# A change to a kernel

A Trainium2 kernel in Tile. Each change is traced through the code before it is run; then its result is given, and at the end why.

## The inputs

From the reference program:

~~~python
D_MODEL = 1024
BATCH = 1
SEQ = 256
DEPTH = 2
D_MIX = D_MODEL
SSD_INNER = D_MODEL // 2
SSD_HEAD_DIM = 64
SSD_HEADS = SSD_INNER // SSD_HEAD_DIM
SSD_GROUPS = 2
SSD_HEADS_PER_GROUP = SSD_HEADS // SSD_GROUPS
SSD_STATE = 64
SSD_CONV = 4
SSD_CHUNK = 128
SSD_CONV_DIM = SSD_INNER + 2 * SSD_GROUPS * SSD_STATE
DT_MIN = 0.001
DT_MAX = 0.1
MLA_HEADS = 4
MLA_Q_RANK = D_MODEL // 4
MLA_KV_RANK = D_MODEL // 8
MLA_NOPE = 64
MLA_ROPE = 32
MLA_V = 64
MLA_OUT = MLA_HEADS * MLA_V
MLA_SCALE = (MLA_NOPE + MLA_ROPE) ** -0.5
MLA_Q_BLOCK = 128
ROPE_THETA = 10000.0
GM_GROUPS = 4
GM_GROUP_DIM = 64
GM_WIDTH = GM_GROUPS * GM_GROUP_DIM
GM_CHUNK = 128
IN_SIZES = (SSD_INNER, SSD_INNER, SSD_GROUPS * SSD_STATE, SSD_GROUPS * SSD_STATE, SSD_HEADS,
            MLA_Q_RANK, MLA_KV_RANK, MLA_ROPE, GM_WIDTH, GM_WIDTH)
D_IN = sum(IN_SIZES)
D_FF = 2816
N_EXPERTS = 8
TOP_K = 2
DN_ALPHA = (2 * DEPTH) ** 0.25
DN_BETA = (8 * DEPTH) ** -0.25
LN_EPS = 1e-5
RMS_EPS = 1e-6
def setup_inputs(seed=0):
    out = dict(first_inputs(seed))
    for name, value in second_inputs(seed + 1).items():
        if name != "x":
            out[name + "_2"] = value
    return out
def setup_inputs(seed=0):
    import zlib
    import numpy as np
    out = dict(_drawn_inputs(seed))
    spreads = {}
    factors = {'ssd_conv_b': 3.813,
     'ssd_d': 4.956,
     'ssd_norm_w': 4.964,
     'mla_q_norm': 8.0,
     'mla_kv_norm': 8.0,
     'gm_ln_g': 8.0,
     'gm_ln_b': 8.0,
     'b_mod_2': 3.017,
     'norm_mix_2': 8.0,
     'moba_q_norm_2': 8.0,
     'moba_k_norm_2': 8.0,
     'moba_out_norm_2': 8.0,
     'diff_q_norm_2': 8.0,
     'diff_k_norm_2': 8.0,
     'diff_lambda_2': 4.617,
     'diff_subln_2': 8.0,
     'norm_ffn_2': 7.094}
    for name, (base, spread) in spreads.items():
        noise = np.random.default_rng([zlib.crc32(name.encode()), seed]).standard_normal(out[name].shape)
        drawn = base * np.exp(spread * noise) if base else spread * noise
        out[name] = __import__('jax').numpy.asarray(drawn.astype(out[name].dtype))
    for name, factor in factors.items():
        out[name] = (out[name] * factor).astype(out[name].dtype)
    return out
~~~

## The kernel

This version passes the check below. Parts that the changes do not touch are left out, as marked.

~~~python
import math
from contextlib import ExitStack, contextmanager
import numpy as np
import concourse.bass as bass
import concourse.tile as tile
from concourse import mybir
from concourse._compat import with_exitstack
F32 = mybir.dt.float32
F32R = mybir.dt.float32r
BF16 = mybir.dt.bfloat16
I32 = mybir.dt.int32
ACT = mybir.ActivationFunctionType
ALU = mybir.AluOpType
AX = mybir.AxisListType
PSUM = bass.MemoryType.PSUM
D = 1024
KD = 8
T = 256
FF = 2816
NE = 8
EPS_LN = 1e-5
EPS = 1e-6
ALPHA = (2 * 2) ** 0.25
MLA_SCALE = 96 ** -0.5
NEG = -1.0e30
C_ID, C_LE, C_LT, C_NEG, C_RT, C_COS, C_SIN, C_INV, C_IOTA, C_TIE, C_END = np.cumsum(
# ... lines 27 to 49 left out
class _Net:
    def __init__(self, ctx, tc, a, out):
        self.tc, self.nc, self.a, self.out = tc, tc.nc, a, out
        self.pools = {}
        self.ctx = ctx
        for name, bufs in (("const", 1), ("raw", 5), ("hi", 5), ("lo", 5), ("x", 3), ("h", 1),
                           ("t", 32), ("macc", 1), ("gate", 2), ("col", 10)):
            self.pools[name] = ctx.enter_context(tc.tile_pool(name=name, bufs=bufs))
        self.pp = ctx.enter_context(tc.tile_pool(name="ps", bufs=4, space=PSUM))
        self.pa = ctx.enter_context(tc.tile_pool(name="pa", bufs=4, space=PSUM))
        self.n = 0
    def tl(self, pool, shape, dt=F32, tag=None, bufs=None):
        self.n += 1
        kw = {} if bufs is None else {"bufs": bufs}
        return self.pools[pool].tile(shape, dt, name=f"{pool}{self.n}", tag=tag or pool, **kw)
    def sc(self, shape, dt=F32):
        b = int(np.prod(shape[1:])) * (2 if dt == BF16 else 4)
        pool = "t" if b <= 128 else "sh" if b <= 512 else "s1" if b <= 1088 else "s2" if b <= 2048 else "s4" if b <= 4096 else "s8"
        return self.tl(pool, shape, dt)
    @contextmanager
    def phase(self, **sizes):
        saved = dict(self.pools)
        with ExitStack() as st:
            for name, bufs in sizes.items():
                self.pools[name] = st.enter_context(self.tc.tile_pool(name=name, bufs=bufs))
            yield
        self.pools = saved
    def ps(self, shape=(128, 512), dt=F32):
        self.n += 1
        return self.pp.tile(list(shape), dt, name=f"ps{self.n}", tag="ps")
    def acc(self):
        self.n += 1
        return self.pa.tile([128, 512], F32, name=f"pa{self.n}", tag="pa")
    def raw(self, src):
        k, n = src.shape[1], src.shape[2]
        t = self.tl("raw", [128, 2048])
        v = t[:, :k * n].rearrange("p (k n) -> p k n", k=k)
        self.nc.sync.dma_start(out=v, in_=src)
        return v
    def split(self, v):
        k, n = v.shape[1], v.shape[2]
        H, L = [], []
        for z in range(0, k, k // 2):
            m = k // 2
            h = self.tl("hi", [128, 1024], F32R)[:, :m * n].rearrange("p (k n) -> p k n", k=m)
            l = self.tl("lo", [128, 1024], F32R)[:, :m * n].rearrange("p (k n) -> p k n", k=m)
            self.nc.scalar.copy(h, v[:, z:z + m])
            self.nc.vector.tensor_tensor(l, v[:, z:z + m], h.bitcast(F32), ALU.subtract)
            H += [h[:, j] for j in range(m)]
            L += [l[:, j] for j in range(m)]
        return H, L
    def wcol(self, w, c0, n=256):
        return self.split(self.raw(w.rearrange("(k p) n -> p k n", p=128)[:, :, c0:c0 + n]))
    def wrow(self, w, r0):
        return self.split(self.raw(w.rearrange("(k p) n -> p k n", p=128)[:, r0:r0 + 2, :]))
    def mm3(self, out, a, b, start, stop):
        mm = self.nc.tensor.matmul
        mm(out, lhsT=a[0], rhs=b[0], start=start, stop=False)
        mm(out, lhsT=a[0], rhs=b[1], start=False, stop=False)
        mm(out, lhsT=a[1], rhs=b[0], start=False, stop=stop)
    def mm(self, out, lhsT, rhs, start=True, stop=True):
        self.nc.tensor.matmul(out, lhsT=lhsT, rhs=rhs, start=start, stop=stop)
    def tr(self, out, in_):
        p = in_.shape[0]
        self.nc.tensor.transpose(out, in_, self.ident[:p, :p])
    def rsqrt(self, v, n):
        V = self.nc.vector
# ... lines 117 to 120 left out
        for _ in range(3):
# ... lines 122 to 127 left out
            y2 = self.sc([128, n])
            V.scalar_tensor_tensor(y2, u, 1.5, y, ALU.subtract, ALU.mult)
            y = y2
        return y
    def evac_split(self, ps, hi, lo, A=None, B=None, f32=None):
        S, V = self.nc.scalar, self.nc.vector
        if A is None:
            S.copy(hi, ps)
            V.tensor_tensor(lo, ps, hi.bitcast(F32), ALU.subtract)
            return
        if B is None:
            for j in range(2):
                S.activation(hi[:, j], ps[:, j], ACT.Copy, scale=A[j])
                V.scalar_tensor_tensor(lo[:, j], ps[:, j], A[j], hi[:, j].bitcast(F32), ALU.mult, ALU.subtract)
            return
        f = f32 if f32 is not None else self.sc([128, 2, ps.shape[2]])
        S.activation(f[:, 0], ps[:, 0], ACT.Identity, bias=B[0], scale=A[0])
        V.tensor_scalar(f[:, 1], ps[:, 1], A[1], B[1], ALU.mult, ALU.add)
        S.copy(hi, f)
        V.tensor_tensor(lo, f, hi.bitcast(F32), ALU.subtract)
    def mod_src(self, key):
        l, s, name = key
        a = self.a
        j = {"shift": 0, "scale": 1, "gate": 2}[name]
        if l < 2:
            return a["ada_w"][l, s], a["ada_b"][l, s], j, 0
        return a["w_mod_2"][l - 2], a["b_mod_2"][l - 2], 3 * s + j, KD
    def mod_start(self, keys):
        self.modq = [k for k in keys if self.wanted is None or k in self.wanted]
        self.modpos = 0
    def fill(self, n):
        nc = self.nc
        V = nc.vector
        for _ in range(n):
            if not self.modq:
                return
            key = self.modq[0]
# ... lines 165 to 202 left out
                    V.scalar_tensor_tensor(c, p[:, 0:KD], 1.0 if name == "scale" else 0.0, bc, ALU.add, ALU.add)
                    self.mods[key] = c
    def mod(self, l, s, name):
        assert (l, s, name) in self.mods, (l, s, name)
        return self.mods[(l, s, name)]
    def setup(self):
        nc, a = self.nc, self.a
        S, V = nc.scalar, nc.vector
        cr = self.tl("const", [16, 128], tag="cr")
        S.dma_start(out=cr[0:8], in_=a["c"].rearrange("b (k p) -> (b k) p", p=128))
        S.dma_start(out=cr[8:16], in_=a["c_2"].rearrange("b (k p) -> (b k) p", p=128))
# ... lines 214 to 231 left out
        def stack(tag, names, eng):
            r = self.sc([128, 128])
            q = 0
            for name in names:
                ap = a[name]
                n = int(np.prod(ap.shape)) // 128
                lead = " ".join("abc"[:len(ap.shape) - 1])
                eng.dma_start(out=r[q:q + n], in_=ap.rearrange(f"{lead} (k p) -> ({lead} k) p", p=128))
                self.off[name] = q
                q += n
            return r, q
        def columns(tag, r, q):
            p = self.ps()
            self.tr(p[:, 0:q], r[:q])
            c = self.tl("const", [128, q], tag=tag)
            V.tensor_copy(c, p[:, 0:q])
            return c
# ... lines 249 to 267 left out
        self.maskb = self.tl("const", [128, 384], BF16, tag="maskb")
# ... lines 269 to 280 left out
    def lam_init(l):
        return 0.8 - 0.6 * math.exp(-0.3 * l)
    def c1(self, name, row):
        q = self.off[name] + row * KD
        return self.col1[:, q:q + KD]
    def rows(self, ap, n):
        t = self.sc([128, n])
        self.nc.gpsimd.dma_start(out=t, in_=ap.partition_broadcast(128))
        return t
    def load_x(self, src):
        x = self.tl("x", [128, 2, D])
        v = src.rearrange("(t p) d -> t p d", p=128)
        for t in range(2):
            self.nc.sync.dma_start(out=x[:, t], in_=v[t])
        return x
    def layer_norm(self, xr):
        V = self.nc.vector
        xn = self.tl("x", [128, 2, D])
# ... lines 299 to 309 left out
    def rms_rows(self, x):
        S, V = self.nc.scalar, self.nc.vector
        xn = self.tl("x", [128, 2, D])
        for t in range(2):
            ss = self.sc([128, 1])
            S.activation(xn[:, t], x[:, t], ACT.Square, accum_out=ss)
            v = self.sc([128, 1])
            V.tensor_scalar(v, ss, 1.0 / D, EPS, ALU.mult, ALU.add)
            r = self.rsqrt(v, 1)
            V.tensor_scalar(xn[:, t], x[:, t], r, None, ALU.mult)
        return xn
    def affine(self, xn, g, b):
        V = self.nc.vector
        x = self.tl("x", [128, 2, D])
        gb = self.tl("raw", [128, 2048])
        for r, row in enumerate((g, b)):
            self.nc.sync.dma_start(out=gb[:, r * D:(r + 1) * D], in_=row.partition_broadcast(128))
        for t in range(2):
            V.tensor_tensor(x[:, t], xn[:, t], gb[:, 0:D], ALU.mult)
            V.tensor_tensor(x[:, t], x[:, t], gb[:, D:], ALU.add)
        return x
    def make_h(self, xn, A, B, keep=False):
        hi = self.tl("h", [128, KD, T], F32R, tag="hh")
        lo = self.tl("h", [128, KD, T], F32R, tag="hl")
        f32 = self.tl("s8", [128, KD, T], tag="xeh", bufs=1) if keep else None
        for q in range(4):
            p = self.ps((128, 2, T))
            for t in range(2):
                for j in range(2):
                    k = 2 * q + j
                    self.tr(p[:, j, t * 128:(t + 1) * 128], xn[:, t, k * 128:(k + 1) * 128])
            s = slice(2 * q, 2 * q + 2)
            self.evac_split(p, hi[:, s], lo[:, s], [A[:, 2 * q + j:2 * q + j + 1] for j in range(2)],
                            [B[:, 2 * q + j:2 * q + j + 1] for j in range(2)], None if f32 is None else f32[:, s])
        return (hi, lo, f32) if keep else (hi, lo)
    def ab(self, l, s, g=None, b=None):
        V = self.nc.vector
        sc, sh = self.mod(l, s, "scale"), self.mod(l, s, "shift")
        if g is None:
            return sc, sh
        A = self.tl("col", [128, KD])
        V.tensor_tensor(A, sc, g, ALU.mult)
        if b is None:
            return A, sh
        B = self.tl("col", [128, KD])
        V.tensor_tensor(B, sc, b, ALU.mult)
        V.tensor_tensor(B, B, sh, ALU.add)
        return A, B
    def resid_ln(self, get, x, gate):
        V = self.nc.vector
        xr = self.tl("x", [128, 2, D])
        for t in range(2):
            for h in range(2):
                s = slice(h * 512, (h + 1) * 512)
                V.tensor_tensor(xr[:, t, s], get(t, h), gate[:, s], ALU.mult)
            V.scalar_tensor_tensor(xr[:, t], x[:, t], ALPHA, xr[:, t], ALU.mult, ALU.add)
        return self.layer_norm(xr)
    def resid(self, get, x, gate):
        V = self.nc.vector
        xr = self.tl("x", [128, 2, D])
        for t in range(2):
            for h in range(2):
                s = slice(h * 512, (h + 1) * 512)
                V.tensor_tensor(xr[:, t, s], get(t, h), gate[:, s], ALU.mult)
            V.tensor_tensor(xr[:, t], x[:, t], xr[:, t], ALU.add)
        return xr
    def proj_nat(self, h, w, c0):
        W = self.wcol(w, c0)
        p = self.ps((128, 2, 256))
        for t in range(2):
            for k in range(KD):
                s = slice(t * 128, (t + 1) * 128)
                self.mm3(p[:, t], (h[0][:, k, s], h[1][:, k, s]), (W[0][k], W[1][k]), k == 0, k == KD - 1)
        return p
    def proj_tr(self, h, W, j, out):
        for k in range(KD):
            s = slice(j * 128, (j + 1) * 128)
            self.mm3(out, (W[0][k][:, s], W[1][k][:, s]), (h[0][:, k], h[1][:, k]), k == 0, k == KD - 1)
    def down(self, accs, blocks):
        mm = self.nc.tensor.matmul
        for t in range(2):
            s = slice(t * 128, (t + 1) * 128)
            for y, W, start, stop in blocks:
                for ia, ib in ((0, 0), (0, 1), (1, 0)):
                    for h in range(2):
                        mm(accs[t][h], lhsT=y[ia][:, s], rhs=W[ib][:, h * 512:(h + 1) * 512],
                           start=start and ia == 0 and ib == 0, stop=stop and ia == 1)
    def ffn(self, h, w1, w3, w2, fill):
        nc = self.nc
        S, V = nc.scalar, nc.vector
        accs = [[self.acc() for _ in range(2)] for _ in range(2)]
        nstep = FF // 256
        pend = []
        def flush():
            g, W, i = pend.pop(0)
            self.down(accs, [((g[0][:, j], g[1][:, j]), (W[0][j], W[1][j]), i == 0 and j == 0, i == nstep - 1 and j == 1)
                             for j in range(2)])
        for i in range(nstep):
            pss = []
            for w in (w1, w3):
                W = self.wcol(w, i * 256)
                p = self.ps((128, 2, T))
                for j in range(2):
                    self.proj_tr(h, W, j, p[:, j])
                pss.append(p)
            W2 = self.wrow(w2, 2 * i)
            sa = self.sc([128, 2, T])
            S.activation(sa, pss[0], ACT.Silu)
            g = self.sc([128, 2, T])
            V.tensor_tensor(g, sa, pss[1], ALU.mult)
            gh, gl = self.sc([128, 2, T], F32R), self.sc([128, 2, T], F32R)
            S.copy(gh, g)
            V.tensor_tensor(gl, g, gh.bitcast(F32), ALU.subtract)
            pend.append(((gh, gl), W2, i))
            if len(pend) > 1:
                flush()
            self.fill(fill)
        flush()
        return lambda t, hh: accs[t][hh]
    def mixer(self, l, h, fill):
        nc, a = self.nc, self.a
        S, V, G = nc.scalar, nc.vector, nc.gpsimd
# ... lines 432 to 437 left out
        src = a["mla_w_qb"][l].rearrange("(k p) (h e) -> p k h e", p=128, h=4)
# ... lines 439 to 442 left out
        G.dma_start(out=wkv, in_=a["mla_w_kvb"][l].rearrange("p (h e) -> p h e", h=4))
        ws = self.sc([128, 4, 128])
        G.dma_start(out=ws, in_=a["gm_w_s"][l].rearrange("g t s -> t g s"))
# ... lines 446 to 457 left out
        for gi in range(3):
            W = self.wcol(w, 512 + 256 * gi)
# ... lines 460 to 496 left out
        ax, e, d, s, s2, pl, mx, dt = (sm() for _ in range(8))
        V.scalar_tensor_tensor(ax, dtx, -1.0, dtx, ALU.mult, ALU.max)
        S.activation(e, ax, ACT.Exp, scale=-1.0)
# ... lines 500 to 541 left out
        st = self.sc([128, 512])
# ... lines 543 to 634 left out
        of = self.sc([128, 2, T])
# ... lines 636 to 640 left out
        for hd in range(4):
# ... lines 642 to 644 left out
            PT = self.probs_T(P)
# ... lines 646 to 709 left out
        for i, (r0, y) in enumerate(parts):
            W = self.wrow(wo, r0)
# ... lines 712 to 714 left out
    def scores(self, qT, kT):
        p = self.acc()
        self.mm(p[:, 0:384], self.identb, self.maskb, True, False)
        self.mm(p[:, 0:128], qT[:, 0:128], kT[:, 0:128], False, False)
        self.mm(p[:, 128:384], qT[:, 128:256], kT[:, 0:256], False, True)
        return p
    def softmax(self, p, scale, scol, sm):
        S, V = self.nc.scalar, self.nc.vector
# ... lines 723 to 725 left out
        nb = self.sc([128, 2])
        if scol is None:
            V.tensor_scalar(nb, m, -scale, None, ALU.mult)
        else:
            V.scalar_tensor_tensor(nb, m, -1.0, scol, ALU.mult, ALU.mult)
        P = self.tl("P", [128, 384])
        for t, s in ((0, slice(0, 128)), (1, slice(128, 384))):
            S.activation(P[:, s], p[:, s], ACT.Exp, bias=nb[:, t:t + 1],
                         scale=scale if scol is None else scol[:, t:t + 1], accum_out=sm[:, t:t + 1])
        return P
    def probs_T(self, P):
        p = self.ps()
        for b in range(3):
            self.tr(p[:, b * 128:(b + 1) * 128], P[:, b * 128:(b + 1) * 128])
        PT = self.tl("P", [128, 384])
        self.nc.scalar.copy(PT, p[:, 0:384])
        return PT
    def moe(self, xn, A, B, hf, fill):
        nc, a = self.nc, self.a
        S, V, G = nc.scalar, nc.vector, nc.gpsimd
        wr = self.sc([128, KD, NE])
        G.dma_start(out=wr, in_=a["moe_router"][0].rearrange("(k p) e -> p k e", p=128))
        p = self.ps()
        for t in range(2):
            for k in range(KD):
                self.mm(p[:, t * 8:t * 8 + 8], hf[:, k, t * 128:(t + 1) * 128], wr[:, k], k == 0, k == KD - 1)
        L = self.sc([128, 2, NE])
        V.tensor_copy(L, p[:, 0:16].rearrange("p (t e) -> p t e", t=2))
        La = L[:, :, :, None].to_broadcast([128, 2, NE, NE])
        Lb = L[:, :, None, :].to_broadcast([128, 2, NE, NE])
        gt, eq = self.sc([128, 2, NE, NE]), self.sc([128, 2, NE, NE])
        V.tensor_tensor(gt, Lb, La, ALU.is_gt)
        V.tensor_tensor(eq, Lb, La, ALU.is_equal)
        tie = self.tie.rearrange("p (e f) -> p e f", e=NE)[:, None].to_broadcast([128, 2, NE, NE])
        V.tensor_tensor(eq, eq, tie, ALU.mult)
        V.tensor_tensor(gt, gt, eq, ALU.add)
        sel = self.sc([128, 2, NE])
        V.reduce_sum(sel, gt, axis=AX.X)
        V.tensor_scalar(sel, sel, 1.5, None, ALU.is_lt)
        m = self.sc([128, 2])
        V.reduce_max(m, L, axis=AX.X)
        gate = self.sc([128, 2, NE])
        V.tensor_tensor(gate, L, m.unsqueeze(2).to_broadcast([128, 2, NE]), ALU.subtract)
        S.activation(gate, gate, ACT.Exp)
        V.tensor_tensor(gate, gate, sel, ALU.mult)
        V.reduce_sum(m, gate, axis=AX.X)
        V.reciprocal(m, m)
        V.tensor_tensor(gate, gate, m.unsqueeze(2).to_broadcast([128, 2, NE]), ALU.mult)
        p = self.ps()
        self.mm(p[:, 0:8], self.tri_lt, sel[:, 0])
        self.mm(p[:, 8:16], self.ones, sel[:, 0], True, False)
        self.mm(p[:, 8:16], self.tri_lt, sel[:, 1], False, True)
        pos = self.sc([128, 2, NE])
        V.scalar_tensor_tensor(pos, p[:, 0:16].rearrange("p (t e) -> p t e", t=2), 1.0, sel, ALU.add, ALU.mult)
        V.tensor_scalar(pos, pos, -1.0, None, ALU.add)
        xh = self.tl("x", [128, 2, D], F32R)
        xl = self.tl("h", [128, 2, D], F32R, tag="hl")
        S.copy(xh, xn)
        V.tensor_tensor(xl, xn, xh.bitcast(F32), ALU.subtract)
        ysum = self.tl("h", [128, 2, D], tag="hh")
        G.memset(ysum, 0.0)
        self.experts(0, pos, gate, xh, xl, A, B, ysum)
        p = self.ps()
        for t in range(2):
            self.mm(p[:, 0:8], self.ones, sel[:, t], t == 0, t == 1)
        cnt = self.sc([128, 1])
        V.reduce_max(cnt, p[:, 0:8], axis=AX.X)
        ci = self.sc([128, 1], I32)
        V.tensor_copy(ci, cnt)
        most = nc.values_load(ci[0:1, 0:1], min_val=0, max_val=T)
        with self.tc.If(most > 128):
            self.experts(128, pos, gate, xh, xl, A, B, ysum)
        return ysum
    def expert_in(self, base, es, pos, gate, xh, xl, A, B):
        S, V = self.nc.scalar, self.nc.vector
        P = self.sc([128, 2, 2, 128], F32R)
        for i, e in enumerate(es):
            for t in range(2):
                V.tensor_scalar(P[:, t, i], self.iota, float(base), pos[:, t, e:e + 1], ALU.add, ALU.is_equal)
        xT = []
        hi = self.tl("s8", [128, KD, 2, 128], F32R, tag="xeh", bufs=1)
        lo = self.tl("s8", [128, KD, 2, 128], F32R, tag="xel", bufs=1)
        for q in range(4):
            p = self.ps((128, 2, 256))
            for j in range(2):
                k = 2 * q + j
                for t in range(2):
                    for i, x in enumerate((xh, xl)):
                        self.mm(p[:, j], x[:, t, k * 128:(k + 1) * 128], P[:, t].rearrange("p i s -> p (i s)"),
                                t == 0 and i == 0, t == 1 and i == 1)
            s = slice(2 * q, 2 * q + 2)
            f3 = lambda ap: ap.rearrange("p k i s -> p k (i s)")
            self.evac_split(p, f3(hi[:, s]), f3(lo[:, s]), [A[:, 2 * q + j:2 * q + j + 1] for j in range(2)],
                            [B[:, 2 * q + j:2 * q + j + 1] for j in range(2)])
        PT, gs = [], []
        for i, e in enumerate(es):
            p = self.ps()
            for t in range(2):
                self.tr(p[:, t * 128:(t + 1) * 128], P[:, t, i].bitcast(F32))
            pt = self.sc([128, T], F32R)
            S.copy(pt, p[:, 0:T])
            PT.append(pt)
            p = self.ps()
            for t in range(2):
                self.mm(p[:, 0:1], P[:, t, i].bitcast(F32), gate[:, t, e:e + 1], t == 0, t == 1)
            g = self.sc([128, 1])
            V.tensor_copy(g, p[:, 0:1])
            gs.append(g)
        return hi, lo, PT, gs
    def experts(self, base, pos, gate, xh, xl, A, B, ysum):
        nc, a = self.nc, self.a
        S, V = nc.scalar, nc.vector
        pre = {}
        w1, w3, w2 = (a[n][0] for n in ("moe_w1", "moe_w3", "moe_w2"))
        blocks = [(f, min(512, FF - f)) for f in range(0, FF, 512)]
        for e in range(NE):
            if e % 2 == 0:
                pre = self.expert_in(base, (e, e + 1), pos, gate, xh, xl, A, B)
            hi, lo, PT, gs = pre
            i = e % 2
            ya = [self.acc() for _ in range(2)]
            pend = []
            def flush():
                g, Ws, f0, n = pend.pop(0)
                for b in range(n // 128):
                    k = f0 // 128 + b
                    W = Ws[b // 2]
                    for ia, ib in ((0, 0), (0, 1), (1, 0)):
                        for h in range(2):
                            nc.tensor.matmul(ya[h], lhsT=g[ia][:, b], rhs=W[ib][b % 2][:, h * 512:(h + 1) * 512],
                                             start=k == 0 and ia == 0 and ib == 0, stop=k == FF // 128 - 1 and ia == 1)
            for f0, n in blocks:
                pss = []
                for w in (w1[e], w3[e]):
                    p = self.ps()
                    wv = w.rearrange("(k p) n -> p k n", p=128)
                    kk = 2048 // n
                    for k0 in range(0, KD, kk):
                        W = self.split(self.raw(wv[:, k0:k0 + kk, f0:f0 + n]))
                        for k in range(k0, k0 + kk):
                            self.mm3(p[:, 0:n], (hi[:, k, i], lo[:, k, i]), (W[0][k - k0], W[1][k - k0]), k == 0, k == KD - 1)
                    pss.append(p)
                W2 = [self.wrow(w2[e], f0 // 128 + 2 * b) for b in range(n // 256)]
                sa = self.sc([128, 512])
                S.activation(sa[:, 0:n], pss[0][:, 0:n], ACT.Silu)
                g = self.sc([128, 512])
                V.tensor_tensor(g[:, 0:n], sa[:, 0:n], pss[1][:, 0:n], ALU.mult)
                p = self.ps((128, 4, 128))
                nb = n // 128
                for b in range(nb):
                    self.tr(p[:, b], g[:, b * 128:(b + 1) * 128])
                gh, gl = self.sc([128, 4, 128], F32R), self.sc([128, 4, 128], F32R)
                S.copy(gh[:, 0:nb], p[:, 0:nb])
                V.tensor_tensor(gl[:, 0:nb], p[:, 0:nb], gh[:, 0:nb].bitcast(F32), ALU.subtract)
                pend.append(((gh, gl), W2, f0, n))
                if len(pend) > 1:
                    flush()
            flush()
            yh, yl = self.sc([128, 2, 512], F32R), self.sc([128, 2, 512], F32R)
            for h in range(2):
                S.activation(yh[:, h], ya[h], ACT.Copy, scale=gs[i])
                V.scalar_tensor_tensor(yl[:, h], ya[h], gs[i], yh[:, h].bitcast(F32), ALU.mult, ALU.subtract)
            for t in range(2):
                for h in range(2):
                    p = self.acc()
                    s = slice(t * 128, (t + 1) * 128)
                    self.mm(p, PT[i][:, s], yh[:, h], True, False)
                    self.mm(p, PT[i][:, s], yl[:, h], False, True)
                    q = slice(h * 512, (h + 1) * 512)
                    V.tensor_tensor(ysum[:, t, q], p, ysum[:, t, q], ALU.add)
    def rope_setup(self):
        nc, a = self.nc, self.a
        S, V, G = nc.scalar, nc.vector, nc.gpsimd
        pi = self.sc([128, 2], I32)
        G.dma_start(out=pi, in_=a["positions_2"].rearrange("b (t p) -> p (b t)", p=128))
        pf = self.sc([128, 2])
        V.tensor_copy(pf, pi)
        inv = self.cst_inv
        sm = lambda: self.sc([128, 2, 8])
        ang = sm()
        for t in range(2):
            V.tensor_scalar(ang[:, t], inv, pf[:, t:t + 1], None, ALU.mult)
        MAGIC = 1.5 * 2.0 ** 23
        two_pi = 2 * math.pi
        def rnd(dst, src, unit):
            V.tensor_scalar(dst, src, 1.0 / unit, MAGIC, ALU.mult, ALU.add)
            V.tensor_scalar(dst, dst, MAGIC, None, ALU.subtract)
        def sub_round(x):
            n = sm()
            V.tensor_scalar(n, x, MAGIC, MAGIC, ALU.add, ALU.subtract)
            V.tensor_tensor(x, x, n, ALU.subtract)
# ... lines 917 to 957 left out
    def attn2(self, l, h, fill):
        nc, a = self.nc, self.a
        S, V, G = nc.scalar, nc.vector, nc.gpsimd
# ... lines 961 to 1033 left out
        def attend(u, qkT, v, scol):
# ... lines 1035 to 1042 left out
            for hd in range(4):
                if moba:
                    PT = self.probs_T(Ps[hd])
                    vs = slice(hd * 64, (hd + 1) * 64)
                else:
# ... lines 1048 to 1056 left out
                    PT = self.probs_T(P0)
# ... lines 1058 to 1078 left out
            for j in range(2):
                for t in range(2):
                    self.tr(p[:, j, t * 128:(t + 1) * 128], on[:, t, j * 128:(j + 1) * 128])
            yh, yl = (self.tl("y", [128, 2, T], F32R) for _ in range(2))
            gcol = cc("moba_out_norm_2" if moba else "diff_subln_2")
            self.evac_split(p, yh, yl, [gcol, gcol])
            return yh, yl
        us = [project(0)]
        ys = []
        for u in range(4):
            if u < 3:
                us.append(project(u + 1))
            ys.append(attend(u, *us[u]))
            self.fill(fill)
        accs = [[self.acc() for _ in range(2)] for _ in range(2)]
        for u, y in enumerate(ys):
            W = self.wrow(wo, 2 * u)
            self.down(accs, [((y[0][:, j], y[1][:, j]), (W[0][j], W[1][j]), u == 0 and j == 0, u == 3 and j == 1)
                             for j in range(2)])
        return lambda t, hh: accs[t][hh]
    def run(self, first=0, last=8, x_in=None):
        a, nc = self.a, self.nc
        FFN = dict(s2=12, mraw=4)
        MIX = dict(sh=5, s1=9, s2=18, P=4, mraw=2)
        MOE = dict(s8=1, sh=4, s1=2, s2=6, s4=2)
        ATT = dict(sh=5, s1=3, s2=13, P=4, y=8, mraw=2)
        SC, SH, GA = "scale", "shift", "gate"
        plan = {
            0: [(0, 0, SC), (0, 0, SH)],
            1: [(0, 0, GA), (0, 1, SC), (0, 1, SH)],
# ... lines 1109 to 1115 left out
        self.wanted = None
        if (first, last) != (0, 8):
            self.wanted = {((s - 1) // 2, (s - 1) % 2, n) for s in range(max(first, 1), last + 1) for n in (SC, SH, GA)}
            pre = [k for s in range(max(first, 1)) for k in plan.get(s, [])]
            plan = dict(plan)
            plan[0] = pre
        self.modq = []
        with self.phase(sh=12, s1=1, s2=3, mraw=8):
            self.early = True
            setup = self.setup()
            next(setup)
            self.mod_start(plan[0])
            x = self.load_x(x_in if x_in is not None else a["x"])
            xn, g, b, x_rows = x, None, None, None
            if first == 0:
                xn = self.layer_norm(x)
            self.fill(1000)
            for _ in setup:
                pass
            if first == 0:
                g, b = self.c1("ln0_g", 0), self.c1("ln0_b", 0)
                x_rows = (a["ln0_g"], a["ln0_b"])
            self.rope_setup()
            self.early = False
        for s in range(max(first, 1), min(last, 4) + 1):
            l, i = (s - 1) // 2, (s - 1) % 2
            with self.phase(**(MIX if i == 0 else FFN if l == 0 else MOE)):
                A, B = self.ab(l, i, g, b)
                h = self.make_h(xn, A, B, keep=s == 4)
                if x_rows is not None:
                    x = self.affine(xn, *x_rows)
                self.mod_start(plan.get(s, []))
                if i == 0:
                    get = self.mixer(l, h, 2)
                elif l == 0:
                    get = self.ffn(h, a["ffn_w1"][0], a["ffn_w3"][0], a["ffn_w2"][0], 5)
                else:
                    ysum = self.moe(xn, A, B, h[2], ())
                    get = lambda t, hh: ysum[:, t, hh * 512:(hh + 1) * 512]
                xn = self.resid_ln(get, x, self.mod(l, i, "gate"))
                g, b = self.c1("post_ln_g", s - 1), self.c1("post_ln_b", s - 1)
                x_rows = (a["post_ln_g"][l, i], a["post_ln_b"][l, i])
        if first < 5:
            x = self.affine(xn, *x_rows)
        for s in range(max(first, 5), last + 1):
            l, i = (s - 5) // 2, (s - 5) % 2
            with self.phase(**(FFN if i else ATT)):
                A, B = self.ab(2 + l, i, self.c1("norm_ffn_2" if i else "norm_mix_2", l))
                xn = self.rms_rows(x)
                h = self.make_h(xn, A, B)
                self.mod_start(plan.get(s, []))
                if i == 0:
                    get = self.attn2(l, h, 8)
                else:
                    get = self.ffn(h, a["w_gate_2"][l], a["w_up_2"][l], a["w_down_2"][l], 3)
                x = self.resid(get, x, self.mod(2 + l, i, "gate"))
        v = self.out.rearrange("(t p) d -> t p d", p=128)
        for t in range(2):
            nc.sync.dma_start(out=v[t], in_=x[:, t])
@with_exitstack
def kernel_body(ctx: ExitStack, tc: tile.TileContext, a: dict, out: bass.AP):
    _Net(ctx, tc, a, out).run()
_INS = [
# ... lines 1179 to 1185 left out
def kernel(**inputs):
# ... lines 1187 to 1191 left out
    aps = {
        name[3:-5]: nc.dram_tensor(name, v.shape, mybir.dt.from_np(v.dtype), kind="ExternalInput").ap()
# ... lines 1194 to 1196 left out
    out = nc.dram_tensor("out_0_dram", (1, T, D), F32, kind="ExternalOutput").ap()
# ... lines 1198 to 1202 left out
~~~

## The check

Each version is built for the chip and then run in the instruction-level simulator with its race detector on. The run must end, and the outputs must be finite and agree with the reference within bounds. A version can fail by a data race, a semaphore race, a deadlock, NaN or inf, wrong values, a read of memory that it has not written, or a refusal by the build. The simulator fills memory that was never written with NaN and refuses most reads of bytes that still belong to an earlier tile. Tile gives a tile its slot at its first write; tiles of one tag take their slots in the order in which the code first writes them, while other ready work may be reordered; a deadlock over slots is found when the kernel is built. The race detector takes semaphore waits and drains, with what follows from them, as order. Queue order serves between TensorE's matmuls and transposes, except in the row-tile case below; on another engine it does not order a compute instruction's write after an earlier compute instruction's read, whatever the distance. It also counts as data races, when nothing orders them, two engines on one PSUM bank and 32-partition quadrant, reads included; two matmuls from different row tiles of one tiling mode into one bank and quadrant; and two Pool instructions in which different Q7 cores both read or both write the same 16 partitions, the cores being counted from each operand's start partition. A wait on an engine's compute instruction covers its earlier compute instructions. Most reads of SBUF or PSUM bytes last written under another tensor's name are refused, padding included.

## Change 1, to the kernel above

~~~diff
--- before.py
+++ after.py
@@ -55,8 +55,6 @@
         for name, bufs in (("const", 1), ("raw", 5), ("hi", 5), ("lo", 5), ("x", 3), ("h", 1),
                            ("t", 32), ("macc", 1), ("gate", 2), ("col", 10)):
             self.pools[name] = ctx.enter_context(tc.tile_pool(name=name, bufs=bufs))
-        self.pp = ctx.enter_context(tc.tile_pool(name="ps", bufs=4, space=PSUM))
-        self.pa = ctx.enter_context(tc.tile_pool(name="pa", bufs=4, space=PSUM))
         self.n = 0
     def tl(self, pool, shape, dt=F32, tag=None, bufs=None):
         self.n += 1
@@ -71,15 +69,19 @@
         saved = dict(self.pools)
         with ExitStack() as st:
             for name, bufs in sizes.items():
-                self.pools[name] = st.enter_context(self.tc.tile_pool(name=name, bufs=bufs))
+                kw = {"space": PSUM} if name in ("pp", "pa", "ya") else {}
+                self.pools[name] = st.enter_context(self.tc.tile_pool(name=name, bufs=bufs, **kw))
             yield
         self.pools = saved
     def ps(self, shape=(128, 512), dt=F32):
         self.n += 1
-        return self.pp.tile(list(shape), dt, name=f"ps{self.n}", tag="ps")
+        return self.pools["pp"].tile(list(shape), dt, name=f"ps{self.n}", tag="pp")
     def acc(self):
         self.n += 1
-        return self.pa.tile([128, 512], F32, name=f"pa{self.n}", tag="pa")
+        return self.pools["pa"].tile([128, 512], F32, name=f"pa{self.n}", tag="pa")
+    def ya(self):
+        self.n += 1
+        return self.pools["ya"].tile([128, 512], F32, name=f"ya{self.n}", tag="ya")
     def raw(self, src):
         k, n = src.shape[1], src.shape[2]
         t = self.tl("raw", [128, 2048])
@@ -129,7 +131,7 @@
             V.scalar_tensor_tensor(y2, u, 1.5, y, ALU.subtract, ALU.mult)
             y = y2
         return y
-    def evac_split(self, ps, hi, lo, A=None, B=None, f32=None):
+    def evac_split(self, ps, hi, lo, A=None, B=None):
         S, V = self.nc.scalar, self.nc.vector
         if A is None:
             S.copy(hi, ps)
@@ -140,7 +142,7 @@
                 S.activation(hi[:, j], ps[:, j], ACT.Copy, scale=A[j])
                 V.scalar_tensor_tensor(lo[:, j], ps[:, j], A[j], hi[:, j].bitcast(F32), ALU.mult, ALU.subtract)
             return
-        f = f32 if f32 is not None else self.sc([128, 2, ps.shape[2]])
+        f = self.sc([128, 2, ps.shape[2]])
         S.activation(f[:, 0], ps[:, 0], ACT.Identity, bias=B[0], scale=A[0])
         V.tensor_scalar(f[:, 1], ps[:, 1], A[1], B[1], ALU.mult, ALU.add)
         S.copy(hi, f)
@@ -328,10 +330,22 @@
             V.tensor_tensor(x[:, t], xn[:, t], gb[:, 0:D], ALU.mult)
             V.tensor_tensor(x[:, t], x[:, t], gb[:, D:], ALU.add)
         return x
-    def make_h(self, xn, A, B, keep=False):
+    def make_hf(self, xn, A, B):
+        S, V = self.nc.scalar, self.nc.vector
+        f = self.tl("h", [128, KD, T], tag="hh")
+        for q in range(4):
+            p = self.ps((128, 2, T))
+            for t in range(2):
+                for j in range(2):
+                    k = 2 * q + j
+                    self.tr(p[:, j, t * 128:(t + 1) * 128], xn[:, t, k * 128:(k + 1) * 128])
+            k = 2 * q
+            S.activation(f[:, k], p[:, 0], ACT.Identity, bias=B[:, k:k + 1], scale=A[:, k:k + 1])
+            V.tensor_scalar(f[:, k + 1], p[:, 1], A[:, k + 1:k + 2], B[:, k + 1:k + 2], ALU.mult, ALU.add)
+        return f
+    def make_h(self, xn, A, B):
         hi = self.tl("h", [128, KD, T], F32R, tag="hh")
         lo = self.tl("h", [128, KD, T], F32R, tag="hl")
-        f32 = self.tl("s8", [128, KD, T], tag="xeh", bufs=1) if keep else None
         for q in range(4):
             p = self.ps((128, 2, T))
             for t in range(2):
@@ -340,8 +354,8 @@
                     self.tr(p[:, j, t * 128:(t + 1) * 128], xn[:, t, k * 128:(k + 1) * 128])
             s = slice(2 * q, 2 * q + 2)
             self.evac_split(p, hi[:, s], lo[:, s], [A[:, 2 * q + j:2 * q + j + 1] for j in range(2)],
-                            [B[:, 2 * q + j:2 * q + j + 1] for j in range(2)], None if f32 is None else f32[:, s])
-        return (hi, lo, f32) if keep else (hi, lo)
+                            [B[:, 2 * q + j:2 * q + j + 1] for j in range(2)])
+        return hi, lo
     def ab(self, l, s, g=None, b=None):
         V = self.nc.vector
         sc, sh = self.mod(l, s, "scale"), self.mod(l, s, "shift")
@@ -740,7 +754,7 @@
         PT = self.tl("P", [128, 384])
         self.nc.scalar.copy(PT, p[:, 0:384])
         return PT
-    def moe(self, xn, A, B, hf, fill):
+    def route(self, xn, hf):
         nc, a = self.nc, self.a
         S, V, G = nc.scalar, nc.vector, nc.gpsimd
         wr = self.sc([128, KD, NE])
@@ -782,9 +796,11 @@
         xl = self.tl("h", [128, 2, D], F32R, tag="hl")
         S.copy(xh, xn)
         V.tensor_tensor(xl, xn, xh.bitcast(F32), ALU.subtract)
-        ysum = self.tl("h", [128, 2, D], tag="hh")
-        G.memset(ysum, 0.0)
-        self.experts(0, pos, gate, xh, xl, A, B, ysum)
+        ysum = [[self.acc() for _ in range(2)] for _ in range(2)]
+        for t in range(2):
+            for h in range(2):
+                for q in range(2):
+                    self.mm(ysum[t][h][:, q * 256:(q + 1) * 256], self.maskb[:, 128:256], self.maskb[:, 128:384], True, False)
         p = self.ps()
         for t in range(2):
             self.mm(p[:, 0:8], self.ones, sel[:, t], t == 0, t == 1)
@@ -792,19 +808,44 @@
         V.reduce_max(cnt, p[:, 0:8], axis=AX.X)
         ci = self.sc([128, 1], I32)
         V.tensor_copy(ci, cnt)
-        most = nc.values_load(ci[0:1, 0:1], min_val=0, max_val=T)
+        return pos, gate, xh, xl, ysum, ci
+    def moe_over(self, st, A, B, MOE):
+        pos, gate, xh, xl, ysum, ci = st
+        most = self.nc.values_load(ci[0:1, 0:1], min_val=0, max_val=T)
         with self.tc.If(most > 128):
-            self.experts(128, pos, gate, xh, xl, A, B, ysum)
-        return ysum
+            with self.phase(**MOE):
+                self.experts(128, pos, gate, xh, xl, A, B, ysum, self.granules(), False)
+    def granules(self):
+        a = self.a
+        w1, w3, w2 = (a[n][0] for n in ("moe_w1", "moe_w3", "moe_w2"))
+        order = []
+        for e in range(NE):
+            prev = None
+            for f0 in [*range(0, FF, 512), FF]:
+                n = min(512, FF - f0)
+                if n:
+                    kk = 2048 // n
+                    for w in (w1[e], w3[e]):
+                        wv = w.rearrange("(k p) n -> p k n", p=128)
+                        order += [wv[:, k0:k0 + kk, f0:f0 + n] for k0 in range(0, KD, kk)]
+                if prev is not None:
+                    wv = w2[e].rearrange("(k p) n -> p k n", p=128)
+                    order += [wv[:, k:k + 2] for k in range(prev // 128, f0 // 128, 2)]
+                prev = f0
+        return order
     def expert_in(self, base, es, pos, gate, xh, xl, A, B):
         S, V = self.nc.scalar, self.nc.vector
         P = self.sc([128, 2, 2, 128], F32R)
         for i, e in enumerate(es):
             for t in range(2):
                 V.tensor_scalar(P[:, t, i], self.iota, float(base), pos[:, t, e:e + 1], ALU.add, ALU.is_equal)
-        xT = []
-        hi = self.tl("s8", [128, KD, 2, 128], F32R, tag="xeh", bufs=1)
-        lo = self.tl("s8", [128, KD, 2, 128], F32R, tag="xel", bufs=1)
+        if es[0] % 4 == 0:
+            hi, lo = (self.tl("xe", [128, KD, 2, 128], F32R, tag=t) for t in ("xeh", "xel"))
+        else:
+            hi, lo = self.tl("h", [128, KD, 2, 128], F32R, tag="hh"), self.tl("x", [128, KD, 2, 128], F32R)
+        PT, gs = [], []
+        yield hi, lo, PT, gs
+        f3 = lambda ap: ap.rearrange("p k i s -> p k (i s)")
         for q in range(4):
             p = self.ps((128, 2, 256))
             for j in range(2):
@@ -814,62 +855,75 @@
                         self.mm(p[:, j], x[:, t, k * 128:(k + 1) * 128], P[:, t].rearrange("p i s -> p (i s)"),
                                 t == 0 and i == 0, t == 1 and i == 1)
             s = slice(2 * q, 2 * q + 2)
-            f3 = lambda ap: ap.rearrange("p k i s -> p k (i s)")
-            self.evac_split(p, f3(hi[:, s]), f3(lo[:, s]), [A[:, 2 * q + j:2 * q + j + 1] for j in range(2)],
-                            [B[:, 2 * q + j:2 * q + j + 1] for j in range(2)])
-        PT, gs = [], []
+            f = self.sc([128, 2, 256])
+            for j in range(2):
+                c = slice(2 * q + j, 2 * q + j + 1)
+                S.activation(f[:, j], p[:, j], ACT.Identity, bias=B[:, c], scale=A[:, c])
+            S.copy(f3(hi[:, s]), f)
+            V.tensor_tensor(f3(lo[:, s]), f, f3(hi[:, s]).bitcast(F32), ALU.subtract)
+            yield
         for i, e in enumerate(es):
             p = self.ps()
             for t in range(2):
                 self.tr(p[:, t * 128:(t + 1) * 128], P[:, t, i].bitcast(F32))
+                self.mm(p[:, 256:257], P[:, t, i].bitcast(F32), gate[:, t, e:e + 1], t == 0, t == 1)
             pt = self.sc([128, T], F32R)
             S.copy(pt, p[:, 0:T])
             PT.append(pt)
-            p = self.ps()
-            for t in range(2):
-                self.mm(p[:, 0:1], P[:, t, i].bitcast(F32), gate[:, t, e:e + 1], t == 0, t == 1)
             g = self.sc([128, 1])
-            V.tensor_copy(g, p[:, 0:1])
+            V.tensor_copy(g, p[:, 256:257])
             gs.append(g)
-        return hi, lo, PT, gs
-    def experts(self, base, pos, gate, xh, xl, A, B, ysum):
-        nc, a = self.nc, self.a
+            yield
+    def experts(self, base, pos, gate, xh, xl, A, B, ysum, order, last, ready=()):
+        nc = self.nc
         S, V = nc.scalar, nc.vector
-        pre = {}
-        w1, w3, w2 = (a[n][0] for n in ("moe_w1", "moe_w3", "moe_w2"))
+        mm = nc.tensor.matmul
+        order = list(order)
+        ready = list(ready)
+        def weights():
+            src = order.pop(0)
+            if ready:
+                return ready.pop(0)()
+            return self.split(self.raw(src))
         blocks = [(f, min(512, FF - f)) for f in range(0, FF, 512)]
+        new = lambda e: self.expert_in(base, (e, e + 1), pos, gate, xh, xl, A, B)
+        nxt = new(0)
         for e in range(NE):
-            if e % 2 == 0:
-                pre = self.expert_in(base, (e, e + 1), pos, gate, xh, xl, A, B)
-            hi, lo, PT, gs = pre
             i = e % 2
-            ya = [self.acc() for _ in range(2)]
-            pend = []
-            def flush():
-                g, Ws, f0, n = pend.pop(0)
-                for b in range(n // 128):
-                    k = f0 // 128 + b
-                    W = Ws[b // 2]
+            if i == 0:
+                got = next(nxt) if e == 0 else got
+                for _ in nxt:
+                    pass
+                hi, lo, PT, gs = got
+                nxt = new(e + 2) if e + 2 < NE else iter(())
+                got = None
+            ya = [self.ya() for _ in range(2)]
+            def down(prev, b0):
+                g, f0 = prev
+                W = weights()
+                for b in range(2):
+                    k = f0 // 128 + b0 + b
                     for ia, ib in ((0, 0), (0, 1), (1, 0)):
                         for h in range(2):
-                            nc.tensor.matmul(ya[h], lhsT=g[ia][:, b], rhs=W[ib][b % 2][:, h * 512:(h + 1) * 512],
-                                             start=k == 0 and ia == 0 and ib == 0, stop=k == FF // 128 - 1 and ia == 1)
+                            mm(ya[h], lhsT=g[ia][:, b0 + b], rhs=W[ib][b][:, h * 512:(h + 1) * 512],
+                               start=k == 0 and ia == 0 and ib == 0, stop=k == FF // 128 - 1 and ia == 1)
+            prev = None
             for f0, n in blocks:
                 pss = []
-                for w in (w1[e], w3[e]):
+                for w in range(2):
                     p = self.ps()
-                    wv = w.rearrange("(k p) n -> p k n", p=128)
                     kk = 2048 // n
                     for k0 in range(0, KD, kk):
-                        W = self.split(self.raw(wv[:, k0:k0 + kk, f0:f0 + n]))
+                        W = weights()
                         for k in range(k0, k0 + kk):
                             self.mm3(p[:, 0:n], (hi[:, k, i], lo[:, k, i]), (W[0][k - k0], W[1][k - k0]), k == 0, k == KD - 1)
                     pss.append(p)
-                W2 = [self.wrow(w2[e], f0 // 128 + 2 * b) for b in range(n // 256)]
                 sa = self.sc([128, 512])
                 S.activation(sa[:, 0:n], pss[0][:, 0:n], ACT.Silu)
                 g = self.sc([128, 512])
                 V.tensor_tensor(g[:, 0:n], sa[:, 0:n], pss[1][:, 0:n], ALU.mult)
+                if prev is not None:
+                    down(prev, 0)
                 p = self.ps((128, 4, 128))
                 nb = n // 128
                 for b in range(nb):
@@ -877,22 +931,22 @@
                 gh, gl = self.sc([128, 4, 128], F32R), self.sc([128, 4, 128], F32R)
                 S.copy(gh[:, 0:nb], p[:, 0:nb])
                 V.tensor_tensor(gl[:, 0:nb], p[:, 0:nb], gh[:, 0:nb].bitcast(F32), ALU.subtract)
-                pend.append(((gh, gl), W2, f0, n))
-                if len(pend) > 1:
-                    flush()
-            flush()
+                if prev is not None:
+                    down(prev, 2)
+                    if f0 != 512:
+                        got = got or next(nxt, None)
+                        next(nxt, None)
+                prev = (gh, gl), f0
+            down(prev, 0)
             yh, yl = self.sc([128, 2, 512], F32R), self.sc([128, 2, 512], F32R)
             for h in range(2):
                 S.activation(yh[:, h], ya[h], ACT.Copy, scale=gs[i])
                 V.scalar_tensor_tensor(yl[:, h], ya[h], gs[i], yh[:, h].bitcast(F32), ALU.mult, ALU.subtract)
             for t in range(2):
                 for h in range(2):
-                    p = self.acc()
                     s = slice(t * 128, (t + 1) * 128)
-                    self.mm(p, PT[i][:, s], yh[:, h], True, False)
-                    self.mm(p, PT[i][:, s], yl[:, h], False, True)
-                    q = slice(h * 512, (h + 1) * 512)
-                    V.tensor_tensor(ysum[:, t, q], p, ysum[:, t, q], ALU.add)
+                    self.mm(ysum[t][h], PT[i][:, s], yh[:, h], False, False)
+                    self.mm(ysum[t][h], PT[i][:, s], yl[:, h], False, last and e == NE - 1)
     def rope_setup(self):
         nc, a = self.nc, self.a
         S, V, G = nc.scalar, nc.vector, nc.gpsimd
@@ -1098,10 +1152,11 @@
         return lambda t, hh: accs[t][hh]
     def run(self, first=0, last=8, x_in=None):
         a, nc = self.a, self.nc
-        FFN = dict(s2=12, mraw=4)
-        MIX = dict(sh=5, s1=9, s2=18, P=4, mraw=2)
-        MOE = dict(s8=1, sh=4, s1=2, s2=6, s4=2)
-        ATT = dict(sh=5, s1=3, s2=13, P=4, y=8, mraw=2)
+        FFN = dict(s2=12, mraw=4, pp=4, pa=4)
+        MIX = dict(sh=5, s1=9, s2=18, P=4, mraw=2, pp=4, pa=4)
+        ROUTE = dict(sh=4, s1=2, s2=4)
+        MOE = dict(xe=1, s1=4, s2=6, s4=2)
+        ATT = dict(sh=5, s1=3, s2=13, P=4, y=8, mraw=2, pp=4, pa=4)
         SC, SH, GA = "scale", "shift", "gate"
         plan = {
             0: [(0, 0, SC), (0, 0, SH)],
@@ -1120,7 +1175,7 @@
             plan = dict(plan)
             plan[0] = pre
         self.modq = []
-        with self.phase(sh=12, s1=1, s2=3, mraw=8):
+        with self.phase(sh=12, s1=1, s2=3, mraw=8, pp=4, pa=4):
             self.early = True
             setup = self.setup()
             next(setup)
@@ -1139,19 +1194,28 @@
             self.early = False
         for s in range(max(first, 1), min(last, 4) + 1):
             l, i = (s - 1) // 2, (s - 1) % 2
-            with self.phase(**(MIX if i == 0 else FFN if l == 0 else MOE)):
+            with self.phase(**(MIX if i == 0 else FFN if l == 0 else dict(pp=2, ya=2, pa=4))):
                 A, B = self.ab(l, i, g, b)
-                h = self.make_h(xn, A, B, keep=s == 4)
-                if x_rows is not None:
-                    x = self.affine(xn, *x_rows)
-                self.mod_start(plan.get(s, []))
-                if i == 0:
-                    get = self.mixer(l, h, 2)
-                elif l == 0:
-                    get = self.ffn(h, a["ffn_w1"][0], a["ffn_w3"][0], a["ffn_w2"][0], 5)
+                if s == 4:
+                    with self.phase(**ROUTE):
+                        hf = self.make_hf(xn, A, B)
+                        x = self.affine(xn, *x_rows) if x_rows is not None else x
+                        st = self.route(xn, hf)
+                    if True:
+                        self.moe_over(st, A, B, MOE)
+                    with self.phase(**MOE):
+                        ysum = st[4]
+                        self.experts(0, *st[:4], A, B, ysum, self.granules(), True)
+                    get = lambda t, hh: ysum[t][hh]
                 else:
-                    ysum = self.moe(xn, A, B, h[2], ())
-                    get = lambda t, hh: ysum[:, t, hh * 512:(hh + 1) * 512]
+                    h = self.make_h(xn, A, B)
+                    if x_rows is not None:
+                        x = self.affine(xn, *x_rows)
+                    self.mod_start(plan.get(s, []))
+                    if i == 0:
+                        get = self.mixer(l, h, 2)
+                    else:
+                        get = self.ffn(h, a["ffn_w1"][0], a["ffn_w3"][0], a["ffn_w2"][0], 5)
                 xn = self.resid_ln(get, x, self.mod(l, i, "gate"))
                 g, b = self.c1("post_ln_g", s - 1), self.c1("post_ln_b", s - 1)
                 x_rows = (a["post_ln_g"][l, i], a["post_ln_b"][l, i])
~~~

### Trace

1. Hunks in order.
- `__init__`, `phase`, `ps`, `acc`, `ya`: PSUM pools become per-phase, tags `pp`, `pa`, new `ya`.
- `evac_split`, `make_h`: `f32`/`keep` removed. New `make_hf` writes fp32 `f` (8 KiB) under tag `hh`.
- `route`: `ysum` becomes four `pa` banks seeded by `maskb` matmuls; the GpSimd memset goes.
- `moe_over`: the `If` opens the MOE phase inside itself. `granules` lists the weight slices.
- `expert_in`: now a generator; `hi`/`lo` alternate between `xe` and `hh`/`x`; the gate matmul moves to column 256 of the transpose bank.
- `experts`: `weights()`, `down`, prefetch of the next pair, scatter matmuls straight into `ysum`.
- `run`: new pool sizes; step 4 uses `pp=2, ya=2, pa=4`; overflow pass first; `mod_start` dropped for `s == 4`.

2. PSUM space. Each tile is at most [128, 512] fp32 or equivalent, one bank. Step 4 holds 2+2+4 = 8 banks; the other phases 4+4 = 8. It fits exactly.

3. PSUM slots. Can `pp=2` cycle? `pss[0]` is freed by the Silu and `pss[1]` by `V.tensor_tensor(g...)`. The transpose tile is first written from `g`, so both are free by then. It is freed by `gh`/`gl`. Each generator step after the first takes one `pp` tile and evacuates it before the `yield`. Expert e+1's `ya` waits for expert e's `yh`/`yl`, which depend on nothing later. No cycle.

4. Weight order. Block starts are 0, 512, 1024, 1536, 2048, 2560 (n=256).
- f0=0: kk=4, two slices each of w1 and w3; the loop calls `weights()` four times.
- f0=512: four slices, then w2 rows `range(0, 4, 2)` = 0, 2, taken by `down(prev, 0)` (k=0,1) and `down(prev, 2)` (k=2,3).
- f0=2560: kk=8, one slice each; w2 rows 16, 18.
- f0=2816: n=0, row 20 only, taken by the final `down(prev, 0)` with k=20,21. `stop` falls at k=21.

Supply matches demand at 22 + 11 slices per expert.

5. Generator stepping. Advances occur at f0 = 1024, 1536, 2048, 2560. On e=0 the first advance gives `got` the tuple and runs q=0; then q=1, 2, 3 follow. On e=1 `got` is kept; the two `PT` steps run, then the generator is exhausted. At e=2 `hi, lo, PT, gs = got` is complete. For e=6, 7 `iter(())` yields None and `got` is not used again. Every part of `hi`/`lo` is written before its pair starts.

6. SBUF slots.
- `x` (3): `xn`, `x`, `xh` are live in `route`. The last reader of `xn` is the `xl` subtract, so pair 2's `lo` gets that slot. Pair 6's `lo` is first written during e=4, after e=3 has read pair 2's.
- `hh` (1): `hf` is last read by the router matmuls; pairs 2 and 6 follow on the same timing.
- `xe`: pair 4 is written during e=2, after e=1 has finished with pair 0.
- `s1` (4): `pt` is 1024 B; at most two pairs, four tiles.
- `s2` (6): the peak is `P`, previous `gh`, `gl`, new `gh`, `gl` = 5, with `sa` and `g` already freed. `f` comes after `down(prev, 2)` frees two.
- `pos`, `gate` (64 B) and `ci` (4 B) sit in the global `t` pool, so closing ROUTE leaves them valid.

MOE space was about 16+2+2+12+8 KiB and is now 16+4+12+8 KiB, no growth. `layer_norm` now runs without `sh`/`s1`/`s2`; its tile sizes are left out. `plan[4]` is left out too, but the old `moe` never called `fill`, so the dropped `mod_start` computed nothing.

7. Seeding `ysum`. Per bank, q=0 writes columns 0:256 with start, and q=1 writes 256:512 with start. The Trainium skill, "PSUM — Partial Sum Buffer", states that a first-flagged matmul clears the written-bits of the whole 2 KiB bank on the quadrants it writes, and that an unflagged matmul overwrites where the bit is clear and adds where it is set. After q=1, columns 0:256 have clear bits and 256:512 set bits. The first `self.mm(ysum[t][h], PT[i][:, s], yh[:, h], False, False)` overwrites the low half and adds onto the seed in the high half. That is correct provided the seed is 0, which needs `maskb[:, 128:256]` to be 0. In `scores` those columns mask queries 128:256 against keys 0:128, but the contents are written in `setup`, which is left out. This holds whether the `If` body runs or not. No other tile shares these banks, and `resid_ln` reads them after the last matmul.

8. The gate matmul. All four instructions write one tile, hence one bank, on 128 partitions:
- t=0: `self.tr(p[:, 0:128], ...)`, then `self.mm(p[:, 256:257], P[:, 0, i], gate[:, 0, e], True, False)`. Column 256 holds the gates of tokens 0–127 and its bit is set.
- t=1: `self.tr(p[:, 128:256], ...)`, then `self.mm(p[:, 256:257], P[:, 1, i], gate[:, 1, e], False, True)`.

The Trainium skill, "TensorE: Matmul & The Clock Gate", states that a transpose is a matmul and that matmuls start and end in program order. The second transpose therefore lands between the two halves of the group. Does it clear the bits? It is a stand-alone fp32 write that must overwrite. The cited PSUM rules give a single matmul the first flag, and describe transposes packed into one bank as each carrying it. So the transpose carries the flag and clears column 256's bit along with the rest of the bank. The t=1 matmul then overwrites instead of adding.

The old code kept this group in its own `p = self.ps()`, with no transpose in between; that separation is gone.

9. Consequence. A slot is filled by one token. For a slot filled from tokens 0–127, the column of `P[:, 1, i]` is all zero, so `g` becomes 0. `yh`/`yl` are scaled by `gs[i]`, so those rows vanish, and tokens 0–127 get zero MoE output from all eight experts. The transposed data in columns 0:256 is intact, since only bits are cleared. Column 256 was written under this tile's name, so the read is legal and finite. `S.copy(pt, ...)` and `V.tensor_copy(g, ...)` share the bank, and Tile serializes two engines on one tile's bank.

10. Remaining operands. `make_hf` repeats the old arithmetic with [128, 1] scale and bias columns. Each added VectorE instruction has at most one PSUM input and starts at partition 0. `resid_ln` reads `ysum[t][hh]` as [128, 512], matching `gate[:, s]`.

11. Weighing. No slot cycle, space overflow, race or unwritten read follows from the printed lines. Possible earlier stops are pools opened inside the `If`, `layer_norm` without the larger scratch pools, and the two starts per `ysum` bank. The lost partial sum in step 8 occurs on every schedule and removes the expert contribution for half the tokens. The forecast is a run that ends with finite but wrong values.

Verdict before the run: it gives wrong values (chance of passing: 7 in 100).

### Result

The version deadlocked.

~~~text
DeadlockException: Deadlock detected!
Tile mraw4922_21176 (needed by I-21177, InstDMACopy from kernel.py::177) is waiting for a slot of tag 'mraw' of pool 'mraw' (bufs=2); all of that tag's slots are held by mraw4920_21170, mraw4921_21173.
Tile macc4919_21169 (needed by I-21172, InstTensorScalarPtr from kernel.py::180) is waiting for a slot of tag 'macc' of pool 'macc' (bufs=1); all of that tag's slots are held by macc4825_20772.
Tile x1242_6109 (needed by I-5610, BassTileConditionalBlock from kernel.py::815) is waiting for a slot of tag 'x' of pool 'x' (bufs=3); only 2 of that tag's slots are held (by x1099_5516, x1111_5570), but this control-flow block can't start until as many are free as its body uses.
If the tiles on a line above must be live at the same time, raise bufs= for their tag or give some of them another tag.
  line 1262, in kernel: with tile.TileContext(nc) as tc:
~~~

## Trying a fix

The `x` line is the root: block I-5610 is the `If` of `moe_over`. Counting names, x1099 is `affine`'s result, x1111 is `xh`, and x1242 is pair 2's `lo`. Both held tiles are read after the block. The body makes two `x` tiles, for pairs 2 and 6, so it asks for two free slots up front; one of three is free. Step 6 counted pairs 2 and 6 in turn. The change's `self.tl("x", ...)` set it off. The `mraw` and `macc` lines belong to later modulation work, likely stalled behind the block. `lo` needs a slot wholly inside MOE; raising `x` would cost every phase. `hh` has one slot, free once `hf` is read. Step 8's gate fault, hidden until now, is mended by issuing both transposes first.

~~~diff
--- before.py
+++ after.py
@@ -843,5 +843,5 @@
             hi, lo = (self.tl("xe", [128, KD, 2, 128], F32R, tag=t) for t in ("xeh", "xel"))
         else:
-            hi, lo = self.tl("h", [128, KD, 2, 128], F32R, tag="hh"), self.tl("x", [128, KD, 2, 128], F32R)
+            hi, lo = self.tl("h", [128, KD, 2, 128], F32R, tag="hh"), self.tl("xe", [128, KD, 2, 128], F32R, tag="xeo")
         PT, gs = [], []
         yield hi, lo, PT, gs
@@ -867,4 +867,5 @@
             for t in range(2):
                 self.tr(p[:, t * 128:(t + 1) * 128], P[:, t, i].bitcast(F32))
+            for t in range(2):
                 self.mm(p[:, 256:257], P[:, t, i].bitcast(F32), gate[:, t, e:e + 1], t == 0, t == 1)
             pt = self.sc([128, T], F32R)
~~~

The block then asks for no `x` slot, and pairs 2 and 6 share one `xeo` slot in turn, as pairs 0 and 4 share `xeh`. MOE grows by 8 KiB to about 48 KiB, still below MIX's printed pools. With no transpose inside the gate group, its second matmul adds. The open risks are the `ysum` seed, which needs zeros in `maskb[:, 128:256]`, its two unclosed starts per bank, and pools opened inside the `If`. A pass is likely. Chance of passing: 77 in 100.

The patched version stopped with an error in the simulator.

~~~text
RuntimeError: I-5579: start=True matmul into pa1113_5574 clears the has_written bits of its PSUM bank on partitions 0-127 while an accumulation group is still open there (no stop=True yet): that group's next start=False matmul would overwrite its partial sums instead of accumulating
~~~

### A second try, on top of the first

The slot deadlock is gone; building finished and the simulator started, so the first cause held. A second fault, hidden until now, shows. Counting names from x1111 (`xh`), then `xl`, pa1113 is `ysum[0][0]`, seeded at q=0 with start True and stop False. I-5579 is its q=1 seed, starting again in the same bank on the same 128 partitions while the q=0 group is open. Step 7 relied on the cleared low half being overwritten; the simulator refuses the second start. The change's `for q in range(2)` pair set it off, in all four banks. One start per bank must cover all 512 columns, yet `maskb` has only 384. A zeroed BF16 tile of 1024 bytes fits ROUTE's `s1` and also guarantees a zero seed.

~~~diff
--- before.py
+++ after.py
@@ -797,9 +797,10 @@
         S.copy(xh, xn)
         V.tensor_tensor(xl, xn, xh.bitcast(F32), ALU.subtract)
+        zero = self.sc([128, 512], BF16)
+        G.memset(zero, 0.0)
         ysum = [[self.acc() for _ in range(2)] for _ in range(2)]
         for t in range(2):
             for h in range(2):
-                for q in range(2):
-                    self.mm(ysum[t][h][:, q * 256:(q + 1) * 256], self.maskb[:, 128:256], self.maskb[:, 128:384], True, False)
+                self.mm(ysum[t][h], zero[:, 0:128], zero, True, False)
         p = self.ps()
         for t in range(2):
~~~

Each `ysum` bank now gets one start over all 512 columns, so every later scatter matmul adds onto zero, and the stop at the last expert of the main pass closes the group. ROUTE has two `s1` slots and `route` uses neither elsewhere, so at most 2 KiB of space is taken. The remaining risk is another fault further on, such as values around the `If`; the printed lines show none, so a pass is likely. Chance of passing: 83 in 100.

The patched version passed the check.

The check passed, which bears out slot and seed repairs; the patched version was not run on a chip. The gate hunk was never run alone, and no run shows whether the `If` body executed. The patch cures both reported faults and keeps the prefetch, giving up 8 KiB in MOE and the change's removal of the GpSimd memset. "every later scatter matmul adds onto zero" is false: only each bank's first does. "One start per bank must cover all 512 columns" is false too: by the rule that step 7 cites, a start at q=0 alone clears the written-bits of the whole bank, so an unflagged q=1 matmul would overwrite its half. That shorter repair was not run. The gate fault, which the first try states as fact, appeared in no run; its hunk rests on step 8's reading.

## Why change 1 failed

The deciding rule comes from the message: a control-flow block waits until all the slots that its body's new tiles use are free, even if the body would use them in turn. Before the change the `If` body created no `x` tile. The second rule is the simulator's, for matmuls issued as these are: no start may clear the written-bits of a bank on partitions where a group is still open. The old `ysum` was an SBUF tile, zeroed by memset, so it needed no group. On the written-bits rule, a zero seed would lose only zeros. So if the left-out lines of `setup` leave `maskb[:, 128:256]` at zero, the two starts already gave right values, and the second patch then only meets the simulator's rule; its own zeroed tile makes the seed independent of those lines.

On a chip. The build stops while the instructions are being ordered, so no program exists and nothing reaches a chip.

The trace in hindsight. Step 6 went wrong: "The last reader of `xn` is the `xl` subtract, so pair 2's `lo` gets that slot. Pair 6's `lo` is first written during e=4, after e=3 has read pair 2's." The lifetimes are right, but the step assumed that one free slot would serve both tiles in turn, as in straight-line code. It never separated the `base=128` pass from the `base=0` pass.

Of the `If`, step 11 suspected only "pools opened inside the `If`", and it wrongly stated "No slot cycle". Its forecast of a run that ends, and with it the verdict of wrong values, was false too: the build stopped.

Step 11 did list "the two starts per `ysum` bank" as a possible earlier stop, and the first try ran into it. Step 7 judged only the values there, not the open group. Steps 8 and 9 agree with the PSUM rules they cite, but no run reached the gate matmuls in their unpatched order. If the second transpose carries the flag, as step 8 concludes, it starts while the gate group is open, and by the second message's rule the simulator would refuse it rather than let the run end with wrong values. The counts in steps 2, 4 and 5 recount correctly: 8 banks, and 22 + 11 slices.

To carry over. When the body of a `tc.If` creates tiles under a tag of an outer pool, count the slots held across the block: the block's demand for that tag is met if the free remainder is at least the number of tiles of that tag the body creates, counted up to `bufs`; the body before the change created far more `raw` tiles than that pool's five slots, and that kernel passed. Lifetimes that do not overlap inside the body did not suffice here. When a bank is seeded for a long accumulation, let only the first matmul there carry the start, and no other on those partitions until the group has stopped. That start clears the written-bits of the whole bank, so columns it does not write need no start of their own.
